# A change to a kernel

A Trainium2 kernel in raw Bass. Each change is traced through the code before it is run; then its result is given, and at the end why.

## The inputs

From the reference program:

~~~python
D_MODEL = 1024
BATCH = 1
SEQ = 1024
DEPTH = 2
DEC_BATCH = 8
DEC_SEQ = 1
PAST_LEN = 1024
PAGE_SIZE = 128
HEAD_DIM = 64
N_HEADS_EVEN = D_MODEL // HEAD_DIM
HEADS_A = N_HEADS_EVEN // 2
HEADS_B = N_HEADS_EVEN - HEADS_A
D_A = HEADS_A * HEAD_DIM
D_B = HEADS_B * HEAD_DIM
D_MIX_EVEN = D_A + D_B
P_EVEN = 3 * D_A + HEADS_A + 3 * D_B
SCALE = HEAD_DIM ** -0.5
ROPE_DIM = HEAD_DIM // 4
ROPE_THETA = 500000.0
Q_BLOCK = 128
DILATIONS = (1, 4, 16)
DIL_BAND = 128
WIN_MAX = DIL_BAND * max(DILATIONS)
CHUNK = 128
D_C = D_MODEL
C_GROUPS = 8
C_GROUP_DIM = D_C // C_GROUPS
D_FF = -(-8 * D_MODEL // (3 * 256)) * 256
N_EVEN = (DEPTH + 1) // 2
N_ODD = DEPTH // 2
NORM_EPS = 1e-6
kernel_name = 'fox_dilated_gmlp_hybrid_step'
~~~

The reference program's inputs, by name, type and shape:

~~~text
x_prompt: float32 [1, 1024, 1024]
x_sample: float32 [8, 1, 1024]
cache_a_k: float32 [1, 80, 128, 8, 64]
cache_a_v: float32 [1, 80, 128, 8, 64]
cache_a_logf: float32 [1, 80, 128, 8]
state_b_k: float32 [1, 8, 1024, 8, 64]
state_b_v: float32 [1, 8, 1024, 8, 64]
page_table: int32 [8, 8]
norm_mix: float32 [2, 1024]
norm_ffn: float32 [2, 1024]
w_in_even: float32 [1, 1024, 3080]
b_forget: float32 [1, 8]
g_q_a: float32 [1, 64]
g_k_a: float32 [1, 64]
g_q_b: float32 [1, 64]
g_k_b: float32 [1, 64]
w_out_even: float32 [1, 1024, 1024]
w_in_c: float32 [1, 1024, 2048]
g_v_c: float32 [1, 1024]
b_v_c: float32 [1, 1024]
w_spatial: float32 [1, 8, 128, 128]
b_spatial: float32 [1, 8, 128]
w_out_c: float32 [1, 1024, 1024]
w_gate_up: float32 [2, 1024, 5632]
w_down: float32 [2, 2816, 1024]
~~~

## The kernel

This version passes the check below. Parts that the changes do not touch are left out, as marked.

~~~python
from contextlib import ExitStack
import concourse.bass as bass
from concourse import mybir
ALU = mybir.AluOpType
ACT = mybir.ActivationFunctionType
AX = mybir.AxisListType.X
F32 = mybir.dt.float32
F32R = mybir.dt.float32r
BF16 = mybir.dt.bfloat16
I32 = mybir.dt.int32
P = 128
D = 1024
# ... lines 13 to 16 left out
TT = 1 + SEQ // P
# ... lines 18 to 32 left out
SPL = 6
# ... lines 34 to 57 left out
def is_first(i):
    return isinstance(i, int) and i == 0
# ... lines 60 to 63 left out
def build(nc, a):
    with ExitStack() as ctx:
# ... lines 66 to 97 left out
        Wh = [place(f"Wh{j}", [P, 1024], F32R) for j in range(SPL)]
        Wl = [place(f"Wl{j}", [P, 1024], F32R) for j in range(SPL)]
# ... lines 100 to 164 left out
        assert BASE_OUT % RAW == 1 and BASE_OUT % SPL == 1
# ... lines 166 to 232 left out
        split_high, split_done, w_used = sem("split_high"), sem("split_done"), sem("w_used")
# ... lines 234 to 249 left out
        def load_wide(sp, base, w, col):
            for j in range(IN_UNITS):
                load_unit(sp, base + j, j + (base % SPL if isinstance(base, int) else 0), rows(w, 2 * j, 2, col, DH), 2)
# ... lines 253 to 286 left out
        def split_unit(pool, n, slot, released):
            h, l, r = Wh[slot % SPL], Wl[slot % SPL], raw[slot % RAW]
# ... lines 289 to 293 left out
        def round_unit(act, n):
            wait_released(act, n - SPL)
            act.wait_ge(raw_in[n % RAW], raw_value(n, n))
            act.activation(Wh[n % SPL][:, :], raw[n % RAW][:, :], ACT.Copy).then_inc(split_high, 1)
        def remainder_unit(pool, n):
            pool.wait_ge(split_high, n + 1)
            pool.tensor_tensor(Wl[n % SPL][:, :], raw[n % RAW][:, :], Wh[n % SPL][:, :].bitcast(F32),
# ... lines 301 to 303 left out
        def wh(n):
            return Wh[n % SPL]
        def wl(n):
            return Wl[n % SPL]
# ... lines 308 to 338 left out
            s["root"].wait(dve, b + 1)
            dve.reciprocal(acc_sq[b][:, 0:n], root[b % 2][:, 0:n]).then_inc(s["rstd"].sem, 1)
            s["rstd"].wait(dve, b + 1)
        def norm_scale(dve, s, g, b, m):
            c0, n = BLOCKS[b]
            u = KT * b + m
            s["low_dve" if m % 2 == 0 else "low_pool"].wait(dve, (u - NH) // 2 + 1)
            dve.scalar_tensor_tensor(hs[u % NH][:, 0:n], xT[:, m, c0:c0 + n], gains[:, g, m:m + 1], acc_sq[b][:, 0:n],
                                     ALU.mult, ALU.mult).then_inc(s["scaled"].sem, 1)
        def norm_high(act, s, b, m):
            c0, n = BLOCKS[b]
            u = KT * b + m
            s["scaled"].wait(act, u + 1)
            act.activation(Xh[:, m, c0:c0 + n], hs[u % NH][:, 0:n], ACT.Copy).then_inc(s["high"].sem, 1)
        def norm_low(eng, s, b, m):
            c0, n = BLOCKS[b]
            u = KT * b + m
            s["high"].wait(eng, u + 1)
            eng.tensor_tensor(Xl[:, m, c0:c0 + n], hs[u % NH][:, 0:n], Xh[:, m, c0:c0 + n].bitcast(F32),
                              ALU.subtract).then_inc(s["low_dve" if m % 2 == 0 else "low_pool"].sem, 1)
        def norm_apply_dve(dve, s, g, b, between=None):
            norm_rstd(dve, s, b)
            for m in range(KT):
                if between:
                    between(m)
                norm_scale(dve, s, g, b, m)
                if m >= 2 and m % 2 == 0:
                    norm_low(dve, s, b, m - 2)
            norm_low(dve, s, b, KT - 2)
        def norm_apply_act(act, s, b, between=None):
            for m in range(KT):
                if between:
                    between(m)
                norm_high(act, s, b, m)
        def norm_apply_pool(pool, s, b):
            for m in range(1, KT, 2):
                norm_low(pool, s, b, m)
        def chain(out, pairs, last=None):
            for j, (w, x) in enumerate(pairs):
                ins = nc.tensor.matmul(out, w, x, start=(j == 0), stop=(j == len(pairs) - 1))
            return ins
        def split_products(w_high, w_low, x_high, x_low):
            return [(w_high, x_high), (w_high, x_low), (w_low, x_high)]
        def unit_products(n, c0, w):
            return [pr for k in range(KT)
                    for pr in split_products(Wh[n % SPL][:, k * P:(k + 1) * P], Wl[n % SPL][:, k * P:(k + 1) * P],
                                             Xh[:, k, c0:c0 + w], Xl[:, k, c0:c0 + w])]
        z_ps, z_free, z_squared, z_sum, z_root, z_rs, z_gain, z_rope1, z_done = (
            sem(n) for n in ("z_ps", "z_free", "z_squared", "z_sum", "z_root", "z_rs", "z_gain", "z_rope1", "z_done"))
        z_out = sems("z_out", NZ)
        bf_in, f_ps, f_out, ft_ps = sem("bf_in"), sem("f_ps"), sem("f_out"), sem("ft_ps")
        ZB = 3
        NZT = 3 * TT
        def wide_products(pe, n0, s0, tt, bank, first, final):
            t0, r = token_columns(tt), token_rows(tt)
            out = ps[0:r, bank, :]
            for k in range(KT):
                if first and k % 2 == 0:
                    pe.wait_ge(split_done, n0 + k // 2 + 1)
                h = Wh[(s0 + k // 2) % SPL][:, (k % 2) * DH:(k % 2 + 1) * DH]
                l = Wl[(s0 + k // 2) % SPL][:, (k % 2) * DH:(k % 2 + 1) * DH]
                xh, xl = Xh[:, k, t0:t0 + r], Xl[:, k, t0:t0 + r]
                nc.tensor.matmul(out, xh, h, start=(k == 0), stop=False)
                nc.tensor.matmul(out, xh, l, start=False, stop=False)
                last = nc.tensor.matmul(out, xl, h, start=False, stop=(k == KT - 1))
                if final and k % 2 == 1 and k < KT - 1:
                    last.then_inc(w_used, 1)
            return last
        def forget_products(pe, b):
            c0, w = BLOCKS[b]
            if b == 0:
                pe.wait_ge(split_done, BASE_FG + 1)
            positive_wait(pe, f_out, b)
            chain(ps[:, 7, 0:w], unit_products(BASE_FG, c0, w)).then_inc(f_ps, 1)
        def input_transpose(pe, tt):
            r = token_rows(tt)
            pe.wait_ge(x_in[tt % NX], 16 * (tt // NX + 1))
            positive_wait(pe, xt_act, tt - 1)
            for m in range(KT):
                last = nc.tensor.transpose(ps[:, 3 + 2 * (tt % 2) + m // 4, m % 4 * P:m % 4 * P + r],
                                           xs[tt % NX][0:r, m * P:(m + 1) * P], ident[0:r, 0:r])
            last.then_inc(xt_ps, 1)
        X_DVE = 2
        ACT_UNITS = (6, 7, 8)
        def input_low(eng, tt):
            r, t0 = token_rows(tt), token_columns(tt)
            eng.wait_ge(x_high, tt + 1)
            eng.tensor_tensor(Xl[:, :, t0:t0 + r], hx[tt % 2][:, :, 0:r], Xh[:, :, t0:t0 + r].bitcast(F32),
                              ALU.subtract).then_inc(x_low_dve if tt < X_DVE else x_low_pool, 1)
        def input_low_wait(eng, tt):
            if 0 <= tt < X_DVE:
                eng.wait_ge(x_low_dve, tt + 1)
            elif tt >= X_DVE:
                eng.wait_ge(x_low_pool, tt - X_DVE + 1)
        def input_square(act, tt):
            r = token_rows(tt)
            act.wait_ge(x_in[tt % NX], 16 * (tt // NX + 1))
            input_low_wait(act, tt - 2)
            act.activation(hx[tt % 2][0:r, :, :].rearrange("p m t -> p (m t)"), xs[tt % NX][0:r, :], ACT.Square,
                           accum_out=ssx[0:r, tt:tt + 1]).then_inc(x_squared, 1)
        def input_copy(act, tt):
            r, t0, bank = token_rows(tt), token_columns(tt), 3 + 2 * (tt % 2)
            act.wait_ge(xt_ps, tt + 1)
            act.activation(xT[:, :, t0:t0 + r], ps[:, bank:bank + 2, :].rearrange("p b (m t) -> p (b m) t", m=4)[:, :, 0:r],
                           ACT.Copy).then_inc(xt_act, 1)
        def input_high(act, tt):
            r, t0 = token_rows(tt), token_columns(tt)
            act.wait_ge(x_scaled, tt + 1)
            act.activation(Xh[:, :, t0:t0 + r], hx[tt % 2][:, :, 0:r], ACT.Copy).then_inc(x_high, 1)
        def input_act(act, tt):
            if tt < TT:
                input_square(act, tt)
                input_copy(act, tt)
                input_high(act, tt)
            if tt == TT - 1:
                act.activation(msx[:, :], ssx[:, :], ACT.Sqrt, bias=eps[:, 0:1], scale=1.0 / D).then_inc(x_std, 1)
        def input_scale(dve, tt):
            r, t0 = token_rows(tt), token_columns(tt)
            dve.wait_ge(x_squared, tt + 1)
            dve.tensor_scalar(eps_ms[0:r, tt:tt + 1], ssx[0:r, tt:tt + 1], EPS / D, EPS * EPS, ALU.mult, ALU.add)
            dve.wait_ge(xt_act, tt + 1)
            input_low_wait(dve, tt - 2)
            dve.tensor_tensor(hx[tt % 2][:, :, 0:r], xT[:, :, t0:t0 + r], gains[:, 0, :].unsqueeze(2).to_broadcast([P, KT, r]),
                              ALU.mult).then_inc(x_scaled, 1)
        def in_pe(pe):
            def step(i):
                for c in range(3):
                    start = is_first(i) and c == 0
                    base = 4 * c + (0 if start else 1)
                    for tt in range(TT):
                        q = c * TT + tt
                        if tt == 1 and not start:
                            pe.wait_ge(z_ps, i * NZT + c * TT)
                            pe.sem_inc(w_used, 1)
                        if start:
                            input_low_wait(pe, tt)
                        positive_wait(pe, z_free, i * NZT + q - ZB + 1)
                        last = wide_products(pe, i * 12 + base, base, tt, q % ZB, tt == 0, tt == TT - 1)
                        last.then_inc(z_ps, 1)
                        if start:
                            for t in ((2, 3) if tt == 0 else (tt + 3,) if tt + 3 < TT else ()):
                                input_transpose(pe, t)
                        if is_first(i) and c == 1 and tt < NB:
                            forget_products(pe, tt)
                        if is_first(i) and c == 1 and tt == NB + 1:
                            pe.wait_ge(f_ps, NB)
                            pe.sem_inc(w_used, 1)
                            forget_transpose(pe)
                    if is_first(i) and c == 1:
                        forget_sums(pe)
            pe.wait_ge(ident_in, 16)
            for tt in range(2):
                input_transpose(pe, tt)
            peeled_loop(pe, 2, step)
            pe.wait_ge(z_ps, 2 * NZT)
            pe.sem_inc(w_used, 1)
        def forget_transpose(pe):
            pe.wait_ge(f_out, NB)
            for tt in range(TT):
                t0 = token_columns(tt)
                last = nc.tensor.transpose(ps[:, 6, tt * HEADS:(tt + 1) * HEADS], fT[:, t0:t0 + P], ident[0:HEADS, 0:HEADS])
            last.then_inc(ft_ps, 1)
        def forget_sums(pe):
            pe.wait_ge(lg, 3)
            pe.wait_ge(zero_set, 2)
            pe.wait_ge(const_in, 16 * CONSTS)
            for u in range(SEQ // P):
                last = chain(ps[0:HEADS, 3 + u // 4, (u % 4) * P:(u % 4 + 1) * P],
                             [(lft[:, t + 1, :], tri[:, :] if t == u else ones[:, :]) for t in range(u + 1)])
            last.then_inc(c_ps, 1)
        def in_store(act, i, c, tt, q):
            r = token_rows(tt)
            dst = qkv_sample[c][i] if tt == 0 else qkv_prompt[c][i, (tt - 1) * P:tt * P, :]
            act.wait_ge(z_done, i * NZT + q + 1)
            act.dma_start(dst, zt[q % NZ][0:r, :]).then_inc(z_out[q % NZ], 16)
        def in_act(act):
            def step(i):
                for c in range(3):
                    for tt in range(TT):
                        if is_first(i) and c == 0 and tt > 0:
                            input_act(act, tt + 3)
                        if is_first(i) and c == 0 and tt == TT - 1:
                            for n in ACT_UNITS:
                                round_unit(act, n)
                        q, r = c * TT + tt, token_rows(tt)
                        if c < 2:
                            n = i * 2 * TT + q
                            act.wait_ge(z_ps, i * NZT + q + 1)
                            positive_wait(act, z_sum, n - 1)
                            act.activation(zsq[q % 2][0:r, :], ps[0:r, q % ZB, :], ACT.Square).then_inc(z_squared, 1)
                        if q > 0:
                            in_store(act, i, (q - 1) // TT, (q - 1) % TT, q - 1)
                        if c < 2:
                            act.wait_ge(z_sum, n + 1)
                            positive_wait(act, z_rs, n)
                            act.activation(zstd[0:r, :], ss[0:r, :], ACT.Sqrt, bias=eps_ms[0:r, tt:tt + 1],
                                           scale=1.0 / HD).then_inc(z_root, 1)
                        if is_first(i) and c == 1 and tt == 5:
                            forget_act(act)
                in_store(act, i, 2, TT - 1, NZT - 1)
            with nc.allow_non_contiguous_dma("512-byte and longer runs"):
                for n in range(4):
                    act.dma_start(raw_first[n][:, :].rearrange("p (a b) -> p a b", a=2),
                                  rows(a["w_in_even"], 2 * n, 2, 0, DH)).then_inc(raw_in[n] if n < RAW else raw_first_in[n - RAW], 16)
            def round_first(n):
                act.wait_ge(raw_in[n] if n < RAW else raw_first_in[n - RAW], 16)
                act.activation(Wh[n][:, :], raw_first[n][:, :], ACT.Copy).then_inc(split_high, 1)
            act.wait_ge(eps_set, 2)
            input_square(act, 0)
            round_first(0)
            input_copy(act, 0)
            input_high(act, 0)
            round_first(1)
            input_square(act, 1)
            input_copy(act, 1)
            round_first(2)
            input_high(act, 1)
            round_first(3)
            input_act(act, 2)
            input_act(act, 3)
            peeled_loop(act, 2, step)
        def in_dve(dve):
            def step(i):
                for c in range(3):
                    if is_first(i) and c == 2:
                        forget_sums_out(dve)
                    for tt in range(TT):
                        if is_first(i) and c == 0 and 0 < tt < TT - 3:
                            input_scale(dve, tt + 3)
                        if is_first(i) and c == 0 and tt == TT - 1:
                            dve.wait_ge(x_std, 1)
                            dve.reciprocal(rstd[:, :], msx[:, :]).then_inc(x_rstd, 1)
                        if is_first(i) and c == 1 and 0 < tt <= NB:
                            forget_copy(dve, tt - 1)
                        if is_first(i) and c == 1 and tt == 5:
                            forget_scores(dve)
                        if is_first(i) and c == 1 and tt == 7:
                            forget_logs(dve)
                        q, r = c * TT + tt, token_rows(tt)
                        z, n = zt[q % NZ], i * 2 * TT + q
                        z3 = z[0:r, :].rearrange("p (h e) -> p h e", h=HEADS)
                        p3 = ps[0:r, q % ZB, :].rearrange("p (h e) -> p h e", h=HEADS)
                        if c == 2:
                            positive_wait(dve, z_out[q % NZ], (i * (NZT // NZ) + q // NZ) * 16)
                            dve.wait_ge(z_ps, i * NZT + q + 1)
                            dve.tensor_scalar(z[0:r, :], ps[0:r, q % ZB, :], rstd[0:r, tt:tt + 1], None, ALU.mult).then_inc(z_free, 1)
                            dve.wait_ge(z_free, i * NZT + q + 1)
                            dve.tensor_scalar(ss[0:1, 0:1], z[0:1, 0:1], 1.0, None, ALU.mult).then_inc(z_done, 1)
                            continue
                        dve.wait_ge(z_squared, n + 1)
                        positive_wait(dve, z_root, n)
                        dve.tensor_reduce(ss[0:r, :], zsq[q % 2][0:r, :].rearrange("p (h e) -> p h e", h=HEADS), AX,
                                          ALU.add).then_inc(z_sum, 1)
                        dve.wait_ge(z_root, n + 1)
                        dve.reciprocal(zrs[0:r, :], zstd[0:r, :]).then_inc(z_rs, 1)
                        positive_wait(dve, z_out[q % NZ], (i * (NZT // NZ) + q // NZ) * 16)
                        dve.wait_ge(z_rs, n + 1)
                        dve.tensor_tensor(z3, p3, zrs[0:r, :].unsqueeze(2).to_broadcast([r, HEADS, HD]),
                                          ALU.mult).then_inc(z_free, 1)
                        dve.wait_ge(z_free, i * NZT + q + 1)
                        dve.tensor_tensor(z3, z3, gqk[0:r, bass.ds(2 * i + c, 1), :].to_broadcast([r, HEADS, HD]),
                                          ALU.mult).then_inc(z_gain, 1)
                        dve.wait_ge(z_gain, n + 1)
                        C = cs[0:r, bass.ds(i, 1), tt, 0:16].to_broadcast([r, HEADS, 16])
                        S1 = cs[0:r, bass.ds(i, 1), tt, 16:24].to_broadcast([r, HEADS, 8])
                        S2_ = cs[0:r, bass.ds(i, 1), tt, 24:32].to_broadcast([r, HEADS, 8])
                        dve.tensor_tensor(rope_u[0:r], z3[:, :, 0:16], C, ALU.mult)
                        dve.tensor_tensor(rope_w[0:r, :, 0:8], z3[:, :, 8:16], S1, ALU.mult)
                        dve.tensor_tensor(rope_w[0:r, :, 8:16], z3[:, :, 0:8], S2_, ALU.mult).then_inc(z_rope1, 1)
                        dve.wait_ge(z_rope1, n + 1)
                        dve.tensor_tensor(z3[:, :, 0:16], rope_u[0:r], rope_w[0:r], ALU.add).then_inc(z_done, 1)
            dve.wait_ge(gain_in, 16)
            input_scale(dve, 0)
            input_scale(dve, 1)
            input_low(dve, 0)
# ... lines 614 to 738 left out
        def unit(u):
            return u // 8, 7 - u % 8
        def chunks(u):
            n = P * (unit(u)[1] + 1)
            return [(512, n), (0, 512)] if n > 512 else [(0, n)]
        chunk_base, group_base = [0], [0]
        for u_ in range(NUNIT):
            chunk_base.append(chunk_base[-1] + len(chunks(u_)))
            group_base.append(group_base[-1] + 2 * (unit(u_)[1] // 4 + 1) + 1)
        def group(u, h, g):
            return group_base[u] + h * (unit(u)[1] // 4 + 1) + g
# ... lines 750 to 842 left out
        def att_pool(pool):
# ... lines 844 to 858 left out
            def split_out(u):
                it, qt = unit(u)
# ... lines 861 to 865 left out
            for u in range(NUNIT + 1):
# ... lines 867 to 870 left out
                if u == NUNIT - 5:
                    pool.wait_ge(log_done, LOG * NS)
                    split_ahead(pool, BASE_OUT)
                if u == NUNIT - 1:
                    pool.wait_ge(s_biased, 2 * chunk_base[NUNIT])
                    split_ahead(pool, BASE_OUT + 1)
        def att_pe(pe):
# ... lines 878 to 886 left out
            def scores(u, c):
                it, qt = unit(u)
# ... lines 889 to 906 left out
            def transpose_weights(u, h):
                if not 0 <= u < NUNIT:
                    return
                qt = unit(u)[1]
# ... lines 911 to 929 left out
            def window(u):
# ... lines 931 to 933 left out
                it, qt = unit(u)
# ... lines 935 to 1009 left out
        def att_act(act):
            def numerators(u, h):
                if u >= NUNIT:
                    return
                n = P * (unit(u)[1] + 1)
# ... lines 1015 to 1019 left out
            def copy_weights(u, h):
                if not 0 <= u < NUNIT:
                    return
                qt = unit(u)[1]
# ... lines 1024 to 1068 left out
        def att_dve(dve):
            def step(ins):
                ins.then_inc(dch, 1)
            def biased(u, c):
                if u >= NUNIT or c >= len(chunks(u)):
                    return
                it, qt = unit(u)
# ... lines 1076 to 1248 left out
        def residual_pool(pool, base, norm, ahead):
# ... lines 1250 to 1253 left out
            for j in range(done):
                b, m = ORDER_NARROW[j]
                add(j)
                if b == NB - 1:
                    ahead(base + m + SPL)
            for b in range(NB):
                if b == NB - 1:
                    ahead(base + HALF + SPL)
                    ahead(base + HALF + 1 + SPL)
                    norm_apply_pool(pool, norm, b)
                    for m in range(HALF + 2, KT):
                        ahead(base + m + SPL)
# ... lines 1266 to 1286 left out
        def ffn_pe(pe, f, base, norm, bank_free, after, between):
            def step(i, is_last):
                jobs = FIRST_STEP if is_first(i) else LAST_STEP if is_last else MIDDLE_STEP
# ... lines 1290 to 1296 left out
                for p, (kind, x, y, half) in enumerate(jobs):
                    if p >= 6:
                        consumed(p - 6)
                    elif is_first(i):
# ... lines 1301 to 1303 left out
                    if kind == "gu":
# ... lines 1305 to 1307 left out
                        if is_first(i) and n == 0:
# ... lines 1309 to 1323 left out
                    if is_first(i) and p == 0:
# ... lines 1325 to 1329 left out
        def ffn_act(act, f, base, after, after_first):
            nxt = base + 6 * STEPS
            def step(i, is_last):
# ... lines 1333 to 1373 left out
                round_unit(act, nxt)
                def inner(m):
                    if m == 2:
                        high(4)
                        round_unit(act, nxt + 1)
                    if m == 4:
                        silu(5)
                        round_unit(act, nxt + 2)
                    if m == 6:
                        high(5)
                        round_unit(act, nxt + 3)
# ... lines 1385 to 1397 left out
        def ffn_dve(dve, f, after, g, after_first, after_add):
            def step(i, is_last):
# ... lines 1400 to 1410 left out
                def add(b, m):
                    c0, w = BLOCKS[b]
                    q = b * KT + m
                    jobs = FIRST_STEP if is_first(i) else LAST_STEP if is_last else MIDDLE_STEP
# ... lines 1415 to 1417 left out
                if not is_last:
                    for k in range(HB):
                        hide(k)
                    if is_first(i):
# ... lines 1422 to 1454 left out
        def ffn_pool(pool, f, base, after):
# ... lines 1456 to 1478 left out
            for n in range(2 * GF, 6):
                split_ahead(pool, nxt + n)
            norm_apply_pool(pool, after, 2)
        def split_ahead(pool, n):
            if n < UNITS:
                split_unit(pool, n, n, (lambda: wait_released(pool, n - SPL)) if n >= SPL else (lambda: None))
# ... lines 1485 to 1497 left out
        def mixing_pe(i, is_last, p):
            pe = nc.tensor
            if is_first(i) and p == GU - 1:
# ... lines 1501 to 1506 left out
            if is_first(i) and p == GU + KT - 1:
# ... lines 1508 to 1713 left out
        def finish_dve(b, m):
            if (b, m) in FIN_AT:
                finish_tile(nc.vector, 1, FIN_AT.index((b, m)))
        FIN_AT = [(1, 1), (1, 3), (1, 5), (1, 7), (2, 3), (2, 5), (2, 7)]
        CONSTS = 11
        block = ctx.enter_context(nc.Block())
        @block.sync
        def _(sp):
            def load_input(tt):
                positive_wait(sp, xt_ps, tt - NX + 1)
                positive_wait(sp, x_squared, tt - NX + 1)
                src = a["x_sample"] if tt == 0 else a["x_prompt"][(tt - 1) * P:tt * P, :]
                sp.dma_start(xs[tt % NX][0:token_rows(tt), :], src).then_inc(x_in[tt % NX], 16)
            with nc.allow_non_contiguous_dma("small constants, once"):
                load_input(0)
                sp.dma_start(ident[:, :], a["c_ident"]).then_inc(ident_in, 16)
                load_input(1)
                sp.dma_start(gains[:, 0, :], a["norm_mix"][0].rearrange("(m p) -> p m", p=P)).then_inc(gain_in, 16)
                load_input(2)
                load_input(3)
                for dst, src in ((cs[:, :, :, :], a["c_rope"]),
                                 (gqk[:, 0, :], a["g_q_a"][0].partition_broadcast(P)),
                                 (gqk[:, 1, :], a["g_k_a"][0].partition_broadcast(P)),
                                 (gqk[:, 2, :], a["g_q_b"][0].partition_broadcast(P)),
                                 (gqk[:, 3, :], a["g_k_b"][0].partition_broadcast(P)),
                                 (tri[:, :], a["c_uo"][:, 0:P]),
                                 (gains[:, 1, :], a["norm_ffn"][0].rearrange("(m p) -> p m", p=P)),
                                 (gains[:, 2, :], a["norm_mix"][1].rearrange("(m p) -> p m", p=P)),
                                 (gains[:, 3, :], a["norm_ffn"][1].rearrange("(m p) -> p m", p=P)),
                                 (gv[:, :], a["g_v_c"][0].rearrange("(m p) -> p m", p=P)),
                                 (bv[:, :], a["b_v_c"][0].rearrange("(m p) -> p m", p=P))):
                    sp.dma_start(dst, src).then_inc(const_in, 16)
                sp.dma_start(bf[:, :], a["b_forget"][0].partition_broadcast(P)).then_inc(bf_in, 16)
            load_input(4)
            load_input(5)
            load_unit(sp, BASE_FG, BASE_FG, rows(a["w_in_even"], 0, KT, 3 * DH, P), KT)
            for tt in range(6, TT):
                load_input(tt)
            def project(i):
                for c in range(3):
                    for j in range(IN_UNITS):
                        if is_first(i) and c == 0:
                            continue
                        n = 1 + 4 * c + j
                        src = a["w_in_even"][2 * j * P:(2 * j + 2) * P, bass.ds(i * (3 * DH + HEADS) + c * DH, DH)]
                        load_unit(sp, i * 12 + n, n, src.rearrange("(k p) n -> p k n", p=P), 2)
                        if is_first(i) and n in (10, 12):
                            pages_sp(sp, (n - 10) // 2)
                        if not is_first(i) and n in (4, 8):
                            pages_sp(sp, 1 + n // 4)
            project(0)
            forget_store(sp)
            with sp.Fori(1, 2) as i:
                project(i)
            att_begin_sp(sp)
            att_sp(sp)
            sp.wait_ge(qk_ps, 4 * PAIRS)
            sp.wait_ge(log_done, LOG * NS)
            load_narrow(sp, BASE_OUT, a["w_out_even"][0], 8)
            load_ffn(sp, BASE_F0, 0, mixing_sp)
            load_wide(sp, BASE_V, a["w_in_c"][0], D)
            load_wide(sp, BASE_V + 4, a["w_in_c"][0], D + DH)
            load_narrow(sp, BASE_U, a["w_in_c"][0], 8)
            sp.wait_ge(G["vs_done"], 2)
            sp.dma_start(a["cv_sample"], vs[:, :]).then_inc(G["cv_out"], 16)
            load_narrow(sp, BASE_OC, a["w_out_c"][0], 8)
            load_ffn(sp, BASE_F1, 1, lambda sp: None)
            sp.wait_ge(lf_out, 32)
            sp.wait_ge(G["cv_out"], 16)
            for j in range(NY):
                sp.wait_ge(y_out[j], 16 * len(range(j, TT, NY)))
        @block.gpsimd
        def _(pool):
            pool.memset(zeros[:, :], 0.0).then_inc(zero_set, 1)
            pool.memset(ones[:, :], 1.0).then_inc(zero_set, 1)
            pool.wait_ge(zero_set, 2)
            for n in range(4):
                pool.wait_ge(split_high, n + 1)
                pool.tensor_tensor(Wl[n][:, :], raw_first[n][:, :], Wh[n][:, :].bitcast(F32), ALU.subtract).then_inc(split_done, 1)
            for tt in range(X_DVE, TT):
                input_low(pool, tt)
                if tt in (4, 6):
                    split_ahead(pool, BASE_FG + (tt - 4) // 2)
            for n in ACT_UNITS:
                remainder_unit(pool, n)
            def project(i):
                for n in range(1, 13):
                    if not is_first(i) or n > ACT_UNITS[-1]:
                        split_unit(pool, i * 12 + n, n, lambda: positive_wait(pool, w_used, i * 12 + n - SPL + 1))
            peeled_loop(pool, 2, project)
            att_pool(pool)
            pool.wait_ge(*ATT_DONE)
            pool.wait_ge(pv_ps, NUNIT)
            for n in range(BASE_OUT + 2, BASE_OUT + SPL):
                split_ahead(pool, n)
            residual_pool(pool, BASE_OUT, n1[1], lambda n: split_ahead(pool, n))
            ffn_pool(pool, FFN[0], BASE_F0, n1[2])
            for n in range(BASE_V + SPL, BASE_OC + SPL):
                split_ahead(pool, n)
            residual_pool(pool, BASE_OC, n1[3], lambda n: split_ahead(pool, n))
            ffn_pool(pool, FFN[1], BASE_F1, None)
        @block.tensor
        def _(pe):
            in_pe(pe)
            forget_pe(pe)
            pe.wait_ge(lg, 14)
            att_pe(pe)
            pe.wait_ge(*ATT_DONE)
            pe.wait_ge(o_low, NUNIT)
            last_of = NB * KT - 5
            narrow_pe(pe, BASE_OUT, op_ps, op_free, n1[1], lambda b: None, lambda j: None)
            ffn_pe(pe, FFN[0], BASE_F0, n1[1], lambda p: pe.wait_ge(op_free, last_of + p), n1[2], mixing_pe)
            gmlp_pe(pe, n1[2])
            narrow_pe(pe, BASE_OC, oc_ps, oc_free, n1[3], lambda b: pe.wait_ge(G["yl"], KT * (b + 1)),
                      lambda j: pe.wait_ge(G["u_gelu"], last_of + j))
            ffn_pe(pe, FFN[1], BASE_F1, n1[3], lambda p: pe.wait_ge(oc_free, last_of + p), None, finish_pe)
            for h in range(2 * TT - 4, 2 * TT):
                finish_half_pe(h)
        @block.scalar
        def _(act):
            in_act(act)
            act.wait_ge(lg, 14)
            att_act(act)
            residual_act(act, op_free, n1[1])
            ffn_act(act, FFN[0], BASE_F0, n1[2], mixing_act)
            gmlp_act(act, n1[2])
            residual_act(act, oc_free, n1[3])
            ffn_act(act, FFN[1], BASE_F1, None, lambda: None)
            for tt in range(TT):
                finish_tile(act, 0, tt)
        @block.vector
        def _(dve):
            dve.memset(eps[:, :], EPS).then_inc(eps_set, 1)
            dve.memset(ssx[:, :], 1.0).then_inc(eps_set, 1)
            in_dve(dve)
            forget_dve(dve)
            att_dve(dve)
            residual_dve(dve, op_ps, op_free, n1[1], 1)
            ffn_dve(dve, FFN[0], n1[2], 2, mixing_dve, lambda b, m: None)
            gmlp_dve(dve, n1[2])
            residual_dve(dve, oc_ps, oc_free, n1[3], 3)
            ffn_dve(dve, FFN[1], None, 0, lambda: None, finish_dve)
            for tt in range(len(FIN_AT), TT):
                finish_tile(dve, 1, tt)
def shape_constants():
    import numpy as np
    f = np.float32
    r, c = np.arange(P)[:, None], np.arange(P)[None, :]
    tri = (r <= c).astype(f)
    dist = SEQ - P + np.arange(P)[:, None] - np.arange(SEQ)[None, :]
    times = sum(((dist >= 0) & (dist % dil == 0) & (dist <= P * dil)).astype(int) for dil in (1, 4, 16))
    dist_bias = np.where(times > 0, np.log(np.maximum(times, 1)) / SCALE, NEG).astype(f)
    inv = (f(500000.0) ** (-np.arange(0, 16, 2, dtype=f) / f(16))).astype(f)
    rope = np.zeros((P, 2, TT, 32), f)
    rope[:, 0, :, 0:16] = 1.0
    for tt in range(TT):
        pos = np.full(P, PAGES * P) if tt == 0 else (tt - 1) * P + np.arange(P)
        ang = (pos.astype(f)[:, None] * inv[None, :]).astype(f).astype(np.float64)
        rope[:, 1, tt, 0:8] = rope[:, 1, tt, 8:16] = np.cos(ang)
        rope[:, 1, tt, 16:24], rope[:, 1, tt, 24:32] = -np.sin(ang), np.sin(ang)
    db = np.zeros((P, NS, 4, HEADS), f)
    mine = np.arange(P)[:, None] == np.arange(NS)[None, :]
    db[:, :, 0, :] = np.where(mine, 0.0, NEG)[:, :, None]
    db[P // 2:, :, 3, :] = np.where(mine[:P // 2], np.log(3.0), NEG)[:, :, None]
    hmask = (np.arange(P)[:, None] % 32 == np.arange(HEADS)[None, :]).astype(f)
    return {"c_ident": np.eye(P, dtype=f), "c_uo": np.concatenate([tri, np.ones((P, SEQ - P), f)], 1),
# ... lines 1880 to 1907 left out
~~~

## The check

Each version is built for the chip and then run in the instruction-level simulator with its race detector on. The run must end, and the outputs must be finite and agree with the reference within bounds. A version can fail by a data race, a semaphore race, a deadlock, NaN or inf, wrong values, a read of memory that it has not written, or a refusal by the build. The simulator fills memory that was never written with NaN and refuses most reads of bytes that still belong to an earlier tile.

## Change 1, to the kernel above

~~~diff
--- before.py
+++ after.py
@@ -419,7 +419,7 @@
                                            xs[tt % NX][0:r, m * P:(m + 1) * P], ident[0:r, 0:r])
             last.then_inc(xt_ps, 1)
         X_DVE = 2
-        ACT_UNITS = (6, 7, 8)
+        ACT_UNITS = (7, 8)
         def input_low(eng, tt):
             r, t0 = token_rows(tt), token_columns(tt)
             eng.wait_ge(x_high, tt + 1)
@@ -1794,6 +1794,7 @@
                 input_low(pool, tt)
                 if tt in (4, 6):
                     split_ahead(pool, BASE_FG + (tt - 4) // 2)
+            split_ahead(pool, SPL)
             for n in ACT_UNITS:
                 remainder_unit(pool, n)
             def project(i):
~~~

### Trace

1. Hunk one: `ACT_UNITS` becomes `(7, 8)`, so unit 6 leaves the `round_unit` loop in `in_act` and the `remainder_unit` loop on the pool engine. Hunk two: the pool engine gains `split_ahead(pool, SPL)`, that is unit 6, before the remainder loop. Touched: `Wh[0]`, `Wl[0]` (6 % 6 = 0), `raw[6 % RAW]`, `split_high`, `split_done`, and the `w_used` wait.

2. Is unit 6 still handled exactly once? `split_ahead` calls `split_unit(pool, 6, 6, ...)`, since 6 < UNITS, with `wait_released(pool, 0)`. `project(0)` keeps `n > ACT_UNITS[-1]`, so n = 9..12; 8 is still the last entry. Units 0 to 3 come from the opening loop, 4 and 5 from `split_ahead(pool, BASE_FG + (tt - 4) // 2)` at tt = 4 and 6, 6 from the new line, 7 and 8 from the remainder loop. Every unit has one owner.

3. Can the new pool wait hang? Unit 6 needs unit 0 released. In `wide_products` at c = 0, tt = 8, `last.then_inc(w_used, 1)` fires at k = 1, 3, 5 for units 0, 1, 2. The tensor engine reaches tt = 8 after `input_low_wait(pe, 8)`, `x_low_pool` at 7. The pool engine issues `input_low` for tt = 2..8 ahead of the new line, so that input exists. No cycle appears here.

4. What does `split_unit` do to `split_high`? Its body past the first line is left out. The counts in the passing version constrain it: `remainder_unit(pool, 6)` waits `split_high >= 7`. The scalar engine gives 4 increments from `round_first` and 1 from unit 6, so 4 and 5 must have supplied two through `split_unit`. The pool split therefore also increments `split_high` once per unit. Its subtraction into `Wl` must follow its write of `Wh`; the exact wait is unseen, but the shared running count suggests n + 1.

5. Was the earlier mixture of writers ordered? Scalar unit 6 came after `wait_released(act, 0)`. The first `w_used` increment comes at tt = 8, after `x_low_pool` reached 7, which the pool engine raises after splitting 4 and 5. So those two increments preceded the scalar one through a chain of waits, and value 7 named unit 6 alone. Later, unit 9 on the pool engine follows `remainder_unit(pool, 8)`, which waited for 9. That handover is ordered too.

6. Is the new handover ordered? Count before: units 0 to 5 give `split_high = 6`. Then the pool engine, on release of unit 0, writes `Wh[0]` and raises the count for unit 6. The scalar engine runs `round_unit(act, 7)`: it waits for release of unit 1, for `raw_in[7 % RAW]`, writes `Wh[1]` and does `.then_inc(split_high, 1)`. Release of unit 1 comes from the k = 3 matmul, six matmuls after that of unit 0. None of these waits involves pool unit 6.

7. Could the load order them? `raw_in[n] if n < RAW else raw_first_in[n - RAW]` with n up to 3 implies RAW below 4, and `BASE_OUT % RAW == 1` excludes 1. With 2 or 3 raw buffers, unit 7 reuses the buffer of unit 5 or 4, never that of 6. The body of `load_unit` is left out, but buffer reuse supplies no edge from 6 to 7. The previous in-order scalar queue, which did supply 6 before 7, no longer covers this pair.

8. Follow the values. If scalar unit 7 completes first, the count goes to 7 while the pool write of `Wh[0]` is still in flight. A pool wait for `split_high >= 7` passes on that foreign increment, and the `Wl[0]` subtraction reads `Wh[0]` without an ordering wait. The Trainium skill states that engines run in parallel and synchronise only by semaphores, and that a Pool instruction may start on one core while others still write the previous output. `remainder_unit(pool, 7)` waits for 8; whether units 7 and 8 from the scalar engine could likewise supply it without 6 depends on RAW.

9. Remaining places: operand types are those of `split_unit` already used for 4 and 5; no tile grows. `split_done` is still raised by the pool engine in unit order, so `split_done >= n0 + k // 2 + 1` on the tensor engine holds.

10. Weighing: no hang and no space fault. The fault is two unordered increments of `split_high`, pool unit 6 and scalar unit 7, with a wait at 7 that either can meet. A race over `Wh[0]` is its consequence and ranks second; the values would often still be right. The forecast is a semaphore race, with the unseen `split_unit` wait as the remaining doubt.

Verdict before the run: it fails with a semaphore race (chance of passing: 9 in 100).

### Result

The version failed with a semaphore race.

~~~text
SemaphoreRace: Activation (I-14419) increments semaphore 121:split_high from 7 to 8 and is not ordered after Pool (I-2849)'s wait for it >= 7, which can be met by Pool (I-2847) (incremented it to 7) and also by this update: on hardware the wait may pass after either.
~~~

## Trying a fix

Steps 6 and 8 found this. Pool (I-2847) raises `split_high` to 7 for unit 6; Activation (I-14419) gives the 8 for unit 7 without waiting for it. One repair is to put that increment after Pool's seventh, which `act.wait_ge(split_high, ACT_UNITS[0])` before the loop does.

~~~diff
--- before.py
+++ after.py
@@ -519,4 +519,5 @@
                             input_act(act, tt + 3)
                         if is_first(i) and c == 0 and tt == TT - 1:
+                            act.wait_ge(split_high, ACT_UNITS[0])
                             for n in ACT_UNITS:
                                 round_unit(act, n)
~~~

Units 0 to 6 give exactly seven increments, so both scalar ones now follow everything that Pool's wait for 7 counted. The new risk is a deadlock at `tt == TT - 1`. Pool needs `w_used` at 1, from the tensor engine at `tt` 8, whose `z_free` wait for 6 needs only scalar work up to `tt` 5, already issued. `round_unit(act, 7)` waits for a later release anyway. The remaining doubt is the left-out raw-buffer waits. Chance of passing: 91 in 100.

The patched version passed the check.

The run confirms that the added wait removes the race and does not deadlock; the patched version was not run on a chip. It cures the fault and keeps unit 6 on the pool. It gives up the overlap of the pool's rounding of unit 6 with the scalar rounding of unit 7. That the release wait of unit 7 is the later one rests on the left-out `wait_released`. The printed code shows no other place to mend.

## Why change 1 failed

The deciding rule is this: an increment that a wait did not count, but whose value it could supply, must come after that wait, or after the increments which the wait counted. In the passing kernel `round_unit(act, 6)` and `round_unit(act, 7)` stood in one scalar queue, so 7 always meant unit 6.

On a chip (not run) an early pass removes the wait between the pool's write of `Wh[0]` and its own read of it. If both operands start at partition 0, each core reads what it wrote itself, and the skill's warning names a different core. The same-core case stays open here, so harm is unclear.

The trace in hindsight. Steps 6 and 8 decided it, and they hold. The recounts agree: 4 + 2 + 1 = 7, `x_low_pool` at 7, six matmuls from one release to the next. Step 4 inferred the pool's increment and wait from the counts, and the message confirms both. Steps 3, 5 and 6 rest on the unprinted `wait_released`, and step 7 on the unprinted `load_unit`. Step 8's aside on the wait at 8 stays open for the failing version, since it depends on RAW; in the patched version neither scalar increment can come before that of unit 6. The race over `Wh[0]` that steps 8 and 10 add could only follow from the early pass, and the message does not report it; the patched version has no such early pass.

To carry over. When a unit of work moves to another engine but still raises a running-count semaphore, check that each neighbouring increment left on the old engine is ordered after every wait whose value it could supply, or after the increments which that wait counts; the old queue's order no longer covers the pair.
